# A change to a kernel

A Trainium2 kernel in raw Bass. Each change is traced through the code before it is run; then its result is given, and at the end why.

## The inputs

From the reference program:

~~~python
D_MODEL = 1024
BATCH = 1
SEQ = 1024
DEPTH = 1
CHUNK = 64
Q_BLOCK = 128
DIFF_HEADS = 4
DIFF_DH = 64
DIFF_QK_W = DIFF_HEADS * 2 * DIFF_DH
DIFF_V_W = DIFF_HEADS * 2 * DIFF_DH
GLA_HEADS = 4
GLA_DK = 64
GLA_DV = 128
GLA_QK_W = GLA_HEADS * GLA_DK
GLA_V_W = GLA_HEADS * GLA_DV
GLA_RANK = 16
GLA_GATE_NORM = 16.0
IN_WIDTHS = (DIFF_QK_W, DIFF_QK_W, DIFF_V_W,
             GLA_QK_W, GLA_QK_W, GLA_V_W, GLA_V_W, GLA_RANK,
             D_MODEL, D_MODEL)
IN_WIDTH = sum(IN_WIDTHS)
N_EXPERTS = 32
TOP_K = 4
D_FF = D_MODEL
SWIGLU_LIMIT = 7.0
SWIGLU_ALPHA = 1.702
MOE_BLOCK = 128
N_MOD = 6
EPS = 1e-6
kernel_name = 'hybrid_diffattn_gla_moe_block'
_drawn_inputs = setup_inputs
def setup_inputs(seed: int = 0) -> dict:
    key = jax.random.key(seed)
    ks = jax.random.split(key, 26)
    f32 = jnp.float32
    L, D, E, F = DEPTH, D_MODEL, N_EXPERTS, D_FF
    def nrm(k, shape, scale):
        return jax.random.normal(k, shape, f32) * scale
    return {
        'x': nrm(ks[0], (BATCH, SEQ, D), 1.0),
        'c': nrm(ks[1], (BATCH, D), 1.0),
        'w_ada': nrm(ks[2], (L, D, N_MOD * D), D ** -0.5),
        'b_ada': nrm(ks[3], (L, N_MOD * D), 0.02),
        'norm1_g': 1.0 + nrm(ks[4], (L, D), 0.1),
        'w_in': nrm(ks[5], (L, D, IN_WIDTH), D ** -0.5),
        'lambda_q1': nrm(ks[6], (L, DIFF_DH), 0.1),
        'lambda_k1': nrm(ks[7], (L, DIFF_DH), 0.1),
        'lambda_q2': nrm(ks[8], (L, DIFF_DH), 0.1),
        'lambda_k2': nrm(ks[9], (L, DIFF_DH), 0.1),
        'diff_norm_g': 1.0 + nrm(ks[10], (L, 2 * DIFF_DH), 0.1),
        'w_alpha_up': nrm(ks[11], (L, GLA_RANK, GLA_QK_W), GLA_RANK ** -0.5),
        'b_alpha': nrm(ks[12], (L, GLA_QK_W), 0.1),
        'gla_norm_g': 1.0 + nrm(ks[13], (L, GLA_DV), 0.1),
        'w_branch_diff': nrm(ks[14], (L, DIFF_V_W, D), DIFF_V_W ** -0.5),
        'w_branch_gla': nrm(ks[15], (L, GLA_V_W, D), GLA_V_W ** -0.5),
        'w_out': nrm(ks[16], (L, D, D), D ** -0.5),
        'norm2_g': 1.0 + nrm(ks[17], (L, D), 0.1),
        'w_router': nrm(ks[18], (L, D, E), D ** -0.5),
        'b_router': nrm(ks[19], (L, E), 0.01),
        'w_gate_up': nrm(ks[20], (L, E, D, 2 * F), D ** -0.5),
        'b_gate_up': nrm(ks[21], (L, E, 2 * F), 0.01),
        'w_down': nrm(ks[22], (L, E, F, D), F ** -0.5),
        'b_down': nrm(ks[23], (L, E, D), 0.01),
        'final_norm_g': 1.0 + nrm(ks[24], (D,), 0.1),
    }
def setup_inputs(seed=0):
    import zlib
    import numpy as np
    out = dict(_drawn_inputs(seed))
    spreads = {}
    factors = {'lambda_q1': 125.968,
     'lambda_k2': 142.472,
     'b_gate_up': 8.0,
     'b_down': 8.0,
     'lambda_k1': 5.047}
    for name, (base, spread) in spreads.items():
        noise = np.random.default_rng([zlib.crc32(name.encode()), seed]).standard_normal(out[name].shape)
        drawn = base * np.exp(spread * noise) if base else spread * noise
        out[name] = jnp.asarray(drawn.astype(out[name].dtype))
    for name, factor in factors.items():
        out[name] = (out[name] * factor).astype(out[name].dtype)
    return out
~~~

## The kernel

This version passes the check below. Parts that the changes do not touch are left out, as marked.

~~~python
import math
from contextlib import ExitStack
import concourse.bass as bass
from concourse import mybir
F32 = mybir.dt.float32
F32R = mybir.dt.float32r
I32 = mybir.dt.int32
U32 = mybir.dt.uint32
ALU = mybir.AluOpType
ACT = mybir.ActivationFunctionType
AX = mybir.AxisListType.X
P = 128
D = 1024
SEQ = 1024
KT = D // P
NT = SEQ // P
# ... lines 17 to 21 left out
NE = 32
TOPK = 4
FF = 1024
EPS = 1e-6
LIMIT = 7.0
# ... lines 27 to 29 left out
N = 512
SLOTS = 2
# ... lines 32 to 36 left out
CH = 4
FC = FF // CH
FIRST_K = 6
TURN_A_K = 5
GATE_MAX = LIMIT / (1.0 + math.exp(-ALPHA * LIMIT))
PASSED = []
def wait_apart(eng, sem, value):
    eng.wait_ge(sem, value)
    eng.sem_inc(PASSED[0], 1)
class Count:
    def __init__(self, eng, sem, base=0):
        self.eng, self.sem, self.base, self.n = eng, sem, base, 0
    def inc(self, ins):
        self.n += 1
        return ins.then_inc(self.sem, 1)
# ... lines 52 to 58 left out
def three(pe, out, a, w, first, last):
    pe.matmul(out, a[0], w[0], start=first, stop=False)
    pe.matmul(out, a[0], w[1], start=False, stop=False)
    return pe.matmul(out, a[1], w[0], start=False, stop=last)
def phase_modulate(nc, m):
    sem, sb = m.sem, m.scoped
# ... lines 65 to 72 left out
        cols = sb(ctx, "small_columns", [P, SMALL], F32)
        csig = sb(ctx, "csig", [P, KT], F32)
        more = sb(ctx, "wada_more", [P, 2, 2, N], F32)
# ... lines 76 to 81 left out
        one = sb(ctx, "one_column", [P, 1], F32)
        pt = m.psum(ctx, "pt0", [P, TURNED, SEQ])
        pv = m.psum(ctx, "pv0", [P, 2, N])
        ps = pv[:, 1, P:P + SMALL]
# ... lines 86 to 94 left out
        summed = sem("m_summed")
# ... lines 96 to 101 left out
        kept = sem("m_kept")
# ... lines 103 to 287 left out
    sem, sb = m.sem, m.scoped
    with ExitStack() as ctx:
        raw = m.win_raw
# ... lines 291 to 296 left out
        ps = m.psum(ctx, "ps1", [P, 4, N])
# ... lines 298 to 305 left out
        stored = [sem(f"p_stored{i}") for i in range(4)]
# ... lines 307 to 355 left out
            def piece(q, k):
                if k == 0 and q:
                    act.wait_ge(raw_in[q % 2], 16 * ((q + 1) // 2))
                act.activation(wH[:, q % 2, k], raw[:, q % 2, k], ACT.Copy).then_inc(hi, 1)
# ... lines 360 to 378 left out
            def piece(q, k):
                dve.wait_ge(hi, q * KT + k + 1)
                dve.tensor_tensor(wL[:, q % 2, k], raw[:, q % 2, k], wH[:, q % 2, k].bitcast(F32), ALU.subtract).then_inc(lo, 1)
# ... lines 382 to 444 left out
    sem, sb = m.sem, m.scoped
    G = 4
    with ExitStack() as ctx:
        raw = sb(ctx, "wg_raw", [P, KT, P], F32)
# ... lines 449 to 453 left out
        bias = sb(ctx, "a_bias", [P, 2, SEQ], F32)
# ... lines 455 to 460 left out
        at = sb(ctx, "a_at", [P, SEQ], F32)
        aT = sb(ctx, "a_aT", [P, SEQ], F32)
        sq = sb(ctx, "a_sq", [P, DV], F32)
        kept = sb(ctx, "a_kept", [P, 2 * NT, DV], F32)
# ... lines 465 to 474 left out
        on = at[:].rearrange("p (b j n) -> p b j n", b=2, j=G)
# ... lines 476 to 479 left out
        once_in = sem("a_once_in")
# ... lines 481 to 492 left out
        turned = sem("a_turned")
# ... lines 494 to 501 left out
        hi = sem("a_hi")
        lo = sem("a_lo")
# ... lines 504 to 513 left out
        U = 2 * NT
# ... lines 515 to 843 left out
    sem, sb = m.sem, m.scoped
# ... lines 845 to 869 left out
        kept = sb(ctx, "g_kept", [P, NT, HEADS, DV], F32)
        on = sb(ctx, "g_on", [P, 2, HEADS, DV], F32)
# ... lines 872 to 877 left out
        once_in = sem("g_once_in")
# ... lines 879 to 899 left out
        gated = sem("g_gated")
        summed = sem("g_summed")
# ... lines 902 to 1153 left out
    sem, sb = m.sem, m.scoped
    with ExitStack() as ctx:
        raw = m.wb_raw
# ... lines 1157 to 1161 left out
        ps = m.psum(ctx, "ps3", [P, 2, 2, N])
# ... lines 1163 to 1168 left out
        summed = sem("b_summed")
# ... lines 1170 to 1258 left out
def routing_tiles(m, ctx, name, rank_ps=None):
    r, sb, sem = Memory(), m.scoped, m.sem
# ... lines 1261 to 1268 left out
    r.at = sb(ctx, name + "_at", [P, TOPK, NE], F32)
# ... lines 1270 to 1272 left out
    r.ps = m.psum(ctx, name + "_ps", [P, 4, P])
# ... lines 1274 to 1304 left out
        ins = dve.tensor_tensor(m.so_far[:, t], m.so_far[:, t - 1], r.mask[:, b], ALU.add)
    else:
        ins = dve.tensor_copy(m.so_far[:, t], r.mask[:, b])
# ... lines 1308 to 1317 left out
        ins = dve.scalar_tensor_tensor(out=r.wc[:, b], in0=r.hot[:, b, k], scalar=w[:, k:k + 1], in1=r.wc[:, b], op0=ALU.mult, op1=ALU.add)
# ... lines 1319 to 1360 left out
def phase_out(nc, m):
    sem, sb = m.sem, m.scoped
    with ExitStack() as ctx:
        more = sb(ctx, "wo_raw", [P, 4 - OUT_AHEAD, D], F32)
        raw = [m.wo_ahead[:, k] if k < OUT_AHEAD else more[:, k - OUT_AHEAD] for k in range(4)]
# ... lines 1366 to 1368 left out
        x2 = sb(ctx, "o_x2", [P, 2, D], F32)
# ... lines 1370 to 1375 left out
        ps = m.psum(ctx, "ps4", [P, 2, D])
# ... lines 1377 to 1382 left out
        zeros = zero[:].unsqueeze(1).to_broadcast([P, 4, D // 4])
# ... lines 1384 to 1388 left out
        zero_out = sem("o_zero_out")
        once_in = sem("o_once_in")
# ... lines 1391 to 1406 left out
        stored = [sem(f"o_stored{i}") for i in range(2)]
        block = ctx.enter_context(nc.Block())
        @block.sync
        def _(sp):
# ... lines 1411 to 1419 left out
            sp.dma_start(wr[:], m.w_router[0].rearrange("(k p) n -> p k n", p=P)).then_inc(once_in, 16)
            sp.dma_start(br[:], m.b_router.to_broadcast([P, NE])).then_inc(once_in, 16)
            for t in range(NT):
# ... lines 1423 to 1438 stand in the diff
                act.wait_ge(raw_in[k % 4], 16 * (k // 4 + 1))
                act.activation(wH[:, k], raw[k % 4], ACT.Copy).then_inc(whi, 1)
# ... lines 1441 to 1556 left out
def phase_route(nc, m):
    sem, sb = m.sem, m.scoped
    ROWS = MAX_ROUNDS + 2
    with ExitStack() as ctx:
# ... lines 1561 to 1570 left out
        row = sb(ctx, "r_row", [1, 4, ROWS], F32)
        row2 = sb(ctx, "r_row2", [1, 8, ROWS], F32)
        braw = sb(ctx, "r_braw", [P, FF], F32)
        pq = sb(ctx, "r_pq", [P, 1], F32)
        pqi = sb(ctx, "r_pqi", [P, 2], I32)
        pc = m.psum(ctx, "pc5", [P, N])
# ... lines 1577 to 1582 stand in the diff
        cummed = sem("r_cummed")
        rows_in = sem("r_rows_in")
        rows_out = sem("r_rows_out")
# ... lines 1586 to 1592 stand in the diff
        def _(sp):
            for j in range(4):
                sp.dma_start(braw[j * NE:(j + 1) * NE], m.b_gate_up[0, :, (j // 2) * FF:(j // 2 + 1) * FF]).then_inc(bias_raw, 16)
            for c in range(2):
                for half in range(2):
# ... lines 1598 to 1606 stand in the diff
            c.step(pool.iota(ridi[:], [[1, ROWS]], base=0, channel_multiplier=0))
# ... lines 1608 to 1627 left out
        def _(pe):
# ... lines 1629 to 1635 left out
                ins = pe.matmul(ptab[0:1, j * ROWS:(j + 1) * ROWS], m.ones[0:NE, 0:1], rv[:, j], start=True, stop=True)
# ... lines 1637 to 1642 stand in the diff
# ... lines 1643 to 1682 left out
            for j in range(4):
                v.inc(dve.tensor_copy(m.table[:, :, j], row2[:, j]))
# ... lines 1685 to 1690 stand in the diff
                v.inc(dve.tensor_tensor(low, braw[j * NE:(j + 1) * NE], low.bitcast(F32), ALU.subtract))
# ... lines 1692 to 1696 left out
def load_gu(m, sp, e, c, b, half, done):
    w = m.w_gate_up[0].rearrange("e (k p) (g n) -> e p k g n", p=P, g=2)
    k = slice(half * (KT // 2), (half + 1) * (KT // 2))
    for g in range(2):
        src = w[bass.ds(e, 1), :, k, g, c * FC:(c + 1) * FC].rearrange("a p k n -> p (a k) n")
        sp.dma_start(m.gu_raw[:, b, k, g], src).then_inc(done, 16)
def load_dn(m, sp, e, c, b, done):
# ... lines 1704 to 1728 stand in the diff
        ys = sb(ctx, "e_y", [P, D], F32)
        warm = sb(ctx, "e_warm", [P, 1], F32)
        dest = sb(ctx, "e_dest", [P, 2, SLOTS, 2], I32)
        p_gu = m.psum(ctx, "e_pgu", [P, 2, 2, FC])
        p_dn = m.psum(ctx, "e_pdn", [P, SLOTS, D])
# ... lines 1734 to 1747 stand in the diff
        pick_used = sem("e_pick_used")
        activated = sem("e_activated")
        a_turned = sem("e_a_turned")
        a_hi_done = sem("e_a_hi_done")
        a_lo_done = sem("e_a_lo_done")
        dn_done = sem("e_dn_done")
        x_hi_done = sem("e_x_hi_done")
        x_lo_done = sem("e_x_lo_done")
        x1_hi_done = sem("e_x1_hi_done")
        x1_lo_done = sem("e_x1_lo_done")
        x_turned = sem("e_x_turned")
        xT_done = sem("e_xT_done")
        dest_kept = sem("e_dest_kept")
        y_out = sem("e_y_out")
        once_in = sem("e_once_in")
        scattered = m.scattered
# ... lines 1764 to 1766 left out
        def expert_of(eng, r):
            return entry(eng, r, 0, NE - 1)
        def rounds(eng, body):
            n = eng.value_load(m.rounds[0:1, 0:1], min_val=1, max_val=MAX_ROUNDS)
            with eng.Fori(0, n) as r:
                U = eng.snap(entry(eng, r, 3, 4 * (MAX_ROUNDS * SLOTS)))
                two = entry(eng, r, 2, 1)
                with eng.If(two > 0):
                    body(r, U, True)
                with eng.Else():
                    body(r, U, False)
            return eng.snap(entry(eng, n - 1, 3, 4 * (MAX_ROUNDS * SLOTS)) + 4 + 4 * entry(eng, n - 1, 2, 1)), n
        def units(two):
            slots = (1, 0) if two else (0,)
# ... lines 1781 to 1788 stand in the diff
                    body()
            else:
                body()
        @block.sync
        def _(sp):
            def gu(e, c, b, half):
# ... lines 1795 to 1804 stand in the diff
            def body(r, U, two, final=False):
                here = expert_of(sp, r)
# ... lines 1807 to 1815 stand in the diff
                            gu(here if c == 0 else there, (c + 3) % CH, (c + 1) % 2, half)
                        else:
                            sp.sem_inc(gu_in[(c + 1) % 2][half], 32)
                    wait_apart(sp, dn_lo_done, KD * q4 + KD * (c + 1))
                    if c < 2 or not final:
# ... lines 1821 to 1829 stand in the diff
                U = sp.snap(entry(sp, r, 3, 4 * (MAX_ROUNDS * SLOTS)))
                two = entry(sp, r, 2, 1)
# ... lines 1832 to 1835 left out
            U = sp.snap(entry(sp, end, 3, 4 * (MAX_ROUNDS * SLOTS)))
            two = entry(sp, end, 2, 1)
            with sp.If(two > 0):
                body(end, U, True, True)
            with sp.Else():
                body(end, U, False, True)
# ... lines 1842 to 1855 stand in the diff
                at = entry(pool, r, 1, NE * LIST - GROUP)
                pool.dma_start(rows[:], m.lists[bass.ds(at, GROUP), :].rearrange("(s p) c -> p s c", p=P)).then_inc(rows_in, 16)
# ... lines 1858 to 1894 left out
        def _(pe):
# ... lines 1896 to 1908 left out
            def turn_a(n):
                pe.wait_ge(activated, n + 2)
                pe.wait_ge(a_lo_done, n + 1)
# ... lines 1912 to 1918 stand in the diff
                    pe.wait_ge(y_out, blocks)
# ... lines 1920 to 1927 stand in the diff
                if half == 0:
                    pe.wait_ge(gathered[s], 16)
                for k in range(4):
                    kk = 4 * half + k
                    ins = pe.transpose(p_dn[:, s, kk * P:(kk + 1) * P], xg[:, s, kk * P:(kk + 1) * P], m.ident[:])
                ins.then_inc(x_turned, 1)
# ... lines 1934 to 1971 stand in the diff
# ... lines 1972 to 1975 left out
            def dn_piece(r, c, j):
# ... lines 1977 to 1979 left out
                act.activation(dn_hi[:, b, j], dn_raw[:, b, j], ACT.Copy).then_inc(dn_hi_done, 1)
            def stage_x(r, i):
# ... lines 1982 to 2006 stand in the diff
            act.activation(warm[:], m.eps[:], ACT.Gelu_apprx_sigmoid)
            for s in (1, 0):
                for half in range(2):
                    act.wait_ge(x_turned, 2 * (1 - s) + half + 1)
                    act.activation(xT[:, s, 4 * half:4 * half + 4].rearrange("p k n -> p (k n)"), p_dn[:, s, half * N:(half + 1) * N], ACT.Copy).then_inc(xT_done, 1)
                if s:
                    high_x1(0)
# ... lines 2014 to 2025 stand in the diff
                        todo = [("g", 1), ("g", 2), ("g", 3)]
                    if s == 1 or not two:
                        act.wait_ge(hidden, n + 2)
                    def piece():
                        if todo:
# ... lines 2031 to 2065 stand in the diff
                b = c % 2
                dve.wait_ge(gu_hi_done, count + 1)
                dve.tensor_tensor(gu_lo[:, b, 2 * j:2 * j + 2], gu_raw[:, b, 2 * j:2 * j + 2].rearrange("p k g n -> p k (g n)"),
                                  gu_hi[:, b, 2 * j:2 * j + 2].bitcast(F32), ALU.subtract).then_inc(gu_lo_done, 1)
            def dn_piece(count, c, j):
# ... lines 2071 to 2111 stand in the diff
            choose(0)
            for j in range(QG):
                gu_piece(j, 0, j)
            low_x1(0)
# ... lines 2116 to 2126 stand in the diff
                        todo = [("g", 1), ("g", 2), ("g", 3)]
                    def piece():
                        if todo:
                            kind, j = todo.pop(0)
                            if kind == "d":
# ... lines 2132 to 2168 stand in the diff
        nrm = sb(ctx, "c_nrm", [P, NT, 4], F32)
# ... lines 2170 to 2175 stand in the diff
        rooted = sem("c_rooted")
        rstd = sem("c_rstd")
        done = sem("c_done")
# ... lines 2179 to 2181 left out
        def _(sp):
            for t in range(NT):
                b = t % 2
# ... lines 2185 to 2196 stand in the diff
                ins.then_inc(biased, 1)
        @block.vector
        def _(dve):
            def scale(t):
# ... lines 2201 to 2203 left out
                dve.wait_ge(rstd, t + 1)
# ... lines 2205 to 2218 stand in the diff
        @block.scalar
# ... lines 2220 to 2230 left out
def build(nc, x, c, w_ada, b_ada, norm1_g, w_in, lambda_q1, lambda_k1, lambda_q2, lambda_k2, diff_norm_g, w_alpha_up, b_alpha,
          gla_norm_g, w_branch_diff, w_branch_gla, w_out, norm2_g, w_router, b_router, w_gate_up, b_gate_up, w_down, b_down,
          final_norm_g, out):
    with ExitStack() as ctx:
# ... lines 2235 to 2241 left out
        def dram(name, shape, dt=F32):
            return nc.dram_tensor(name, shape, dt, kind="Internal").ap()
        m.by_token = dram("proj_by_token", [4, SEQ, N])
# ... lines 2245 to 2254 stand in the diff
            phase_sems.append(nc.alloc_semaphore(name))
            return phase_sems[-1]
# ... lines 2257 to 2260 left out
        m.sem = sem
        m.scoped = lambda c, name, shape, dt: c.enter_context(nc.sbuf_tensor(name, shape, dt))
        m.psum = lambda c, name, shape: c.enter_context(nc.psum_tensor(name, shape, F32))
        sb = lambda name, shape, dt: m.scoped(ctx, name, shape, dt)
        m.gate2 = sb("gate2", [P, D], F32)
        m.ident = sb("ident", [P, P], F32)
        m.eps = sb("eps", [P, 1], F32)
        m.cols = sb("norm_cols", [P, 2], F32)
        m.csil = sb("silu_c", [P, KT], F32)
        m.wcT = sb("weights_transposed", [NE, NT, P], F32)
        m.table = sb("rounds", [1, MAX_ROUNDS + 2, 4], I32)
        m.rounds = sb("round_count", [1, 2], I32)
        vectors = ExitStack()
        m.mod = m.scoped(vectors, "mod", [P, 3 * D], F32)
        with ExitStack() as merged:
            with ExitStack() as scope:
                with ExitStack() as normed:
# ... lines 2278 to 2285 left out
                    scope.enter_context(nc.sbuf_tensor("right_pad", [P, 24], F32, side="right"))
# ... lines 2287 to 2293 left out
                m.wb_raw = ahead.enter_context(nc.sbuf_tensor("wb_raw", [P, 2, 2, HEADS, P], F32, side="right"))
# ... lines 2295 to 2303 left out
            def right(name, shape, dt):
                return routing.enter_context(nc.sbuf_tensor(name, shape, dt, side="right"))
# ... lines 2306 to 2313 left out
        vectors.close()
# ... lines 2315 to 2321 stand in the diff
            m.xg = m.scoped(raw, "e_xg", [P, SLOTS, D], F32)
            m.rows = m.scoped(raw, "e_rows", [P, SLOTS, LIST_WORDS], I32)
            kept = [nc.alloc_semaphore(f"e_kept{i}") for i in range(10)]
# ... lines 2325 to 2330 left out
            phase_sems.extend(kept)
# ... lines 2332 to 2337 stand in the diff
_INS = ["x", "c", "w_ada", "b_ada", "norm1_g", "w_in", "lambda_q1", "lambda_k1", "lambda_q2", "lambda_k2", "diff_norm_g",
# ... lines 2339 to 2355 left out
~~~

## The check

Each version is built for the chip and then run in the instruction-level simulator with its race detector on. The run must end, and the outputs must be finite and agree with the reference within bounds. A version can fail by a data race, a semaphore race, a deadlock, NaN or inf, wrong values, a read of memory that it has not written, or a refusal by the build. The simulator fills memory that was never written with NaN and refuses most reads of bytes that still belong to an earlier tile. The race detector takes semaphore waits and drains, with what follows from them, as order. Queue order serves between TensorE's matmuls and transposes, except in the row-tile case below; on another engine it does not order a compute instruction's write after an earlier compute instruction's read, whatever the distance. It also counts as data races, when nothing orders them, two engines on one PSUM bank and 32-partition quadrant, reads included; two matmuls from different row tiles of one tiling mode into one bank and quadrant; and two Pool instructions in which different Q7 cores both read or both write the same 16 partitions, the cores being counted from each operand's start partition. A wait on an engine's compute instruction covers its earlier compute instructions. Most reads of SBUF or PSUM bytes last written under another tensor's name are refused, padding included.

## Change 1, to the kernel above

~~~diff
--- before.py
+++ after.py
@@ -1423,16 +1423,18 @@
                 rows = slice(t * P, (t + 1) * P)
                 if t == 0:
                     sp.wait_ge(zeroed, 1)
+                sp.dma_start(m.y_sum[rows, :].rearrange("p (a n) -> p a n", a=4), zeros).then_inc(zero_out, 16)
+                if t == 0:
                     sp.dma_start(m.y_sum[SEQ:SEQ + P, :].rearrange("p (a n) -> p a n", a=4), zeros).then_inc(zero_out, 16)
                 sp.wait_ge(added, t + 1)
-                sp.dma_start(m.y_sum[rows, :], x2[:, t % 2]).then_inc(stored[t % 2], 16)
+                sp.dma_start(m.x2[rows, :], x2[:, t % 2]).then_inc(stored[t % 2], 16)
                 if t + 2 < NT:
                     sp.dma_start(xt[:, t % 2], m.x[0, (t + 2) * P:(t + 3) * P, :]).then_inc(x_in[t % 2], 16)
                 sp.wait_ge(h2_done, t + 1)
                 sp.dma_start(m.h2[rows, :], h2[:, t % 2]).then_inc(stored[t % 2], 16)
             for b in range(2):
                 sp.wait_ge(stored[b], 32 * (NT // 2))
-            sp.wait_ge(zero_out, 16)
+            sp.wait_ge(zero_out, 16 * (NT + 1))
         @block.scalar
         def _(act):
             for k in range(KT):
@@ -1577,6 +1579,7 @@
         pw = m.psum(ctx, "pw5", [P, N])
         ptab = m.psum(ctx, "pt5", [P, N])
         pe_of = m.psum(ctx, "pe5", [P, N])
+        pb = m.psum(ctx, "pb5", [P, 2 * KT, NE])
         pool_set = sem("r_pool_set")
         filled = sem("r_filled")
         cum_in = sem("r_cum_in")
@@ -1586,7 +1589,7 @@
         xg_set = sem("r_xg_set")
         bias_raw = sem("r_bias_raw")
         bias_up = sem("r_bias_up")
-        bias_kept = sem("r_bias_kept")
+        bias_turned = sem("r_bias_turned")
         bias_hi = sem("r_bias_hi")
         block = ctx.enter_context(nc.Block())
         @block.sync
@@ -1598,9 +1601,6 @@
                     load_gu(m, sp, 0, c, c, half, m.gu_in[c][half])
                 load_dn(m, sp, 0, c, c, m.dn_in[c])
             sp.wait_ge(bias_up, 1)
-            for j in range(2):
-                sp.dma_start(m.hidden_bias[:, j * FF:(j + 1) * FF], braw[2 * j * NE:(2 * j + 1) * NE]).then_inc(bias_kept, 16)
-            sp.wait_ge(bias_kept, 32)
         @block.gpsimd
         def _(pool):
             c = Count(pool, pool_set)
@@ -1637,6 +1637,11 @@
             pe.matmul(pe_of[:, 0:ROWS], m.ones[0:NE, :], rv[:, 0], start=True, stop=True)
             pe.matmul(ptab[0:1, 4 * ROWS:4 * ROWS + 1], m.ones[0:NE, 0:1], cnt[:, 0:1], start=True, stop=True).then_inc(rows_out, 1)
             turn_weights(pe, m, r, LAST, 0)
+            pe.wait_ge(bias_up, 1)
+            for j in range(2 * KT):
+                rows = slice(j // KT * 2 * NE, (j // KT * 2 + 1) * NE)
+                ins = pe.transpose(pb[:, j], braw[rows, j % KT * P:(j % KT + 1) * P], m.ident[rows, rows])
+            ins.then_inc(bias_turned, 1)
         @block.vector
         def _(dve):
             v = Count(dve, r.vec)
@@ -1685,6 +1690,8 @@
             v.inc(dve.tensor_copy(m.rounds[:, 0:1], ptab[0:1, 4 * ROWS:4 * ROWS + 1]))
             v.step(dve.tensor_scalar(m.rounds[:, 1:2], ptab[0:1, 4 * ROWS:4 * ROWS + 1], -1.0, None, ALU.add))
             keep_weights(dve, m, r, LAST, 0)
+            dve.wait_ge(bias_turned, 1)
+            v.inc(dve.tensor_copy(m.bias_cols[:].rearrange("p e j -> p j e"), pb[:]))
             dve.wait_ge(bias_hi, 1)
             for j in (1, 3):
                 low = m.bias_hl[j * NE:(j + 1) * NE]
@@ -1704,25 +1711,23 @@
     w = m.w_down[0].rearrange("e (k p) n -> e p k n", p=P)
     kd = FC // P
     sp.dma_start(m.dn_raw[:, b], w[bass.ds(e, 1), :, c * kd:(c + 1) * kd, :].rearrange("a p k n -> p (a k) n")).then_inc(done, 16)
-def load_bias(m, sp, e, c, b, done):
-    w = m.hidden_bias.rearrange("e (g n) -> e g n", g=2)
-    sp.dma_start(m.gu_bias[:, b], w[bass.ds(e, 1), :, c * FC:(c + 1) * FC].to_broadcast([P, 2, FC])).then_inc(done, 16)
 def phase_experts(nc, m):
     sem, sb = m.sem, m.scoped
     KD = FC // P
     QG = 4
     with ExitStack() as ctx:
-        gu_raw, dn_raw, bias, pick = m.gu_raw, m.dn_raw, m.gu_bias, m.pick
+        gu_raw, dn_raw, pick = m.gu_raw, m.dn_raw, m.pick
         gu_hi = sb(ctx, "e_gu_hi", [P, 2, KT, 2 * FC], F32R)
         gu_lo = sb(ctx, "e_gu_lo", [P, 2, KT, 2 * FC], F32R)
         dn_hi = sb(ctx, "e_dn_hi", [P, 2, KD, D], F32R)
         dn_lo = sb(ctx, "e_dn_lo", [P, 2, KD, D], F32R)
         xg, rows = m.xg, m.rows
         xT = sb(ctx, "e_xT", [P, SLOTS, KT, P], F32)
-        x_hi = sb(ctx, "e_x_hi", [P, SLOTS, KT, P], F32R)
-        x_lo = sb(ctx, "e_x_lo", [P, SLOTS, KT, P], F32R)
-        a_hi = sb(ctx, "e_a_hi", [P, KD, P], F32R)
-        a_lo = sb(ctx, "e_a_lo", [P, KD, P], F32R)
+        x_hi = sb(ctx, "e_x_hi", [P, KT, SLOTS, P], F32R)
+        x_lo = sb(ctx, "e_x_lo", [P, KT, SLOTS, P], F32R)
+        a_hi = sb(ctx, "e_a_hi", [P, 2, 2, P], F32R)
+        a_lo = sb(ctx, "e_a_lo", [P, 2, 2, P], F32R)
+        bcol = sb(ctx, "e_bias", [P, 2 * KT], F32)
         gb = sb(ctx, "e_gb", [P, 2, FC], F32)
         sg = sb(ctx, "e_sg", [P, FC], F32)
         av = sb(ctx, "e_act", [P, FC], F32)
@@ -1734,14 +1739,13 @@
         p_at = m.psum(ctx, "e_pat", [P, N])
         p_xt = m.psum(ctx, "e_pxt", [P, N])
         gu_in, dn_in, gathered, rows_in = m.gu_in, m.dn_in, m.gathered, m.rows_in
-        bias_in = [sem(f"e_bias_in{i}") for i in range(2)]
+        bias_set = sem("e_bias_set")
         gu_hi_done = sem("e_gu_hi_done")
         gu_lo_done = sem("e_gu_lo_done")
         dn_hi_done = sem("e_dn_hi_done")
         dn_lo_done = sem("e_dn_lo_done")
         hidden = sem("e_hidden")
         x_half_used = sem("e_x_half_used")
-        with_bias = sem("e_with_bias")
         up_clamped = sem("e_up_clamped")
         swished = sem("e_swished")
         picked = sem("e_picked")
@@ -1781,8 +1785,6 @@
             seq = [(c, s) for c in range(CH) for s in slots]
             for l, (c, s) in enumerate(seq):
                 yield l, c, s, s == 0, seq[l - 1]
-        def by_pe(two, c):
-            return not two or c == 0
         def after_first(eng, r, l, body):
             if l == 0:
                 with eng.If(r > 0):
@@ -1795,10 +1797,6 @@
                 load_gu(m, sp, e, c, b, half, gu_in[b][half])
             def dn(e, c, b):
                 load_dn(m, sp, e, c, b, dn_in[b])
-            def bs(e, c, b):
-                load_bias(m, sp, e, c, b, bias_in[b])
-            for b in range(2):
-                sp.sem_inc(bias_in[b], 16)
             for half in range(2):
                 wait_apart(sp, gu_lo_done, (half + 1) * QG // 2)
                 gu(0, 2, 0, half)
@@ -1807,9 +1805,6 @@
                 there = None if final else expert_of(sp, r + 1)
                 q4 = sp.snap(4 * r)
                 for c in range(CH):
-                    if two and c < CH - 1:
-                        wait_apart(sp, with_bias, U + 2 * c + 2)
-                        bs(here, c + 1, (c + 1) % 2)
                     for half in range(2):
                         wait_apart(sp, gu_lo_done, QG * q4 + QG * (c + 1) + (half + 1) * QG // 2)
                         if c == 0 or not final:
@@ -1821,9 +1816,6 @@
                         dn(here if c < 2 else there, (c + 2) % CH, c % 2)
                     else:
                         sp.sem_inc(dn_in[c % 2], 16)
-                if not two:
-                    sp.sem_inc(bias_in[0], 16)
-                    sp.sem_inc(bias_in[1], 32)
             n = sp.value_load(m.rounds[0:1, 0:1], min_val=1, max_val=MAX_ROUNDS)
             end = sp.value_load(m.rounds[0:1, 1:2], min_val=0, max_val=MAX_ROUNDS)
             with sp.Fori(0, end) as r:
@@ -1842,14 +1834,14 @@
             wait_apart(sp, gu_lo_done, 16 * n + 4)
             sp.dma_start(m.c_bd, m.b_down[0]).then_inc(once_in, 16)
             sp.dma_start(m.c_gf, m.final_g.rearrange("(a d) -> a d", a=1).to_broadcast([P, D])).then_inc(once_in, 16)
-            wait_apart(sp, once_in, 32)
+            for t in range(2):
+                sp.dma_start(m.c_x2[:, t], m.x2[t * P:(t + 1) * P, :]).then_inc(once_in, 16)
+            wait_apart(sp, once_in, 64)
             for half in range(2):
                 wait_apart(sp, gu_in[0][half], 64 * n + 64)
                 wait_apart(sp, gu_in[1][half], 64 * n + 32)
             for b in range(2):
                 wait_apart(sp, dn_in[b], 32 * n + 16)
-            wait_apart(sp, bias_in[0], 16 * n + 16)
-            wait_apart(sp, bias_in[1], 32 * n + 16)
         @block.gpsimd
         def _(pool):
             def fetch(r):
@@ -1912,7 +1904,7 @@
                 for k in range(KD):
                     ins = pe.transpose(p_at[:, k * P:(k + 1) * P], av[:, k * P:(k + 1) * P], m.ident[:])
                 ins.then_inc(a_turned, 1)
-            def down(n, q, blocks, c, s):
+            def down(n, b, q, blocks, c):
                 pe.wait_ge(a_lo_done, n + 2)
                 pe.wait_ge(dn_lo_done, KD * q + KD)
                 if c == 0:
@@ -1920,8 +1912,19 @@
                 for half in range(2):
                     cols = slice(half * N, (half + 1) * N)
                     for k in range(KD):
-                        ins = three(pe, p_dn[:, s, cols], (a_hi[:, k], a_lo[:, k]), (dn_hi[:, c % 2, k, cols], dn_lo[:, c % 2, k, cols]),
+                        ins = three(pe, p_dn[:, 0, cols], (a_hi[:, b, k], a_lo[:, b, k]), (dn_hi[:, c % 2, k, cols], dn_lo[:, c % 2, k, cols]),
                                     c == 0 and k == 0, c == CH - 1 and k == KD - 1)
+                ins.then_inc(dn_done, 1)
+            def down_both(n, b, q, blocks, c, t):
+                pe.wait_ge(a_lo_done, n + 2)
+                pe.wait_ge(dn_lo_done, KD * q + t + 1)
+                if c == 0 and t == 0:
+                    pe.wait_ge(y_out, blocks)
+                for s in (1, 0):
+                    for half in range(2):
+                        cols = slice(half * N, (half + 1) * N)
+                        ins = three(pe, p_dn[:, s, cols], (a_hi[:, b, s], a_lo[:, b, s]), (dn_hi[:, c % 2, t, cols], dn_lo[:, c % 2, t, cols]),
+                                    c == 0 and t == 0, c == CH - 1 and t == KD - 1)
                 ins.then_inc(dn_done, 1)
             for i in range(4):
                 s, half = 1 - i // 2, i % 2
@@ -1934,38 +1937,56 @@
             def body(r, U, two):
                 B = pe.snap(U // 4)
                 q4 = pe.snap(4 * r)
+                def second(n, l, c, t):
+                    if two:
+                        down_both(n, l % 2, q4 + c, B + 2, c, t)
+                    else:
+                        down(n, l % 2, q4 + c, B + 2, c)
                 for l, c, s, last, (pc, ps) in units(two):
                     n = U + l
+                    t = 1 - s
                     pe.wait_ge(up_clamped, n + 1)
-                    if c == 0 and s == 1:
-                        pe.wait_ge(x1_lo_done, r + 1)
                     for k in range(KT):
-                        if c == 0 and s == 0 and k % (KT // 2) == 0:
+                        if l == 0 and k % (KT // 2) == 0:
                             pe.wait_ge(x_lo_done, 2 * r + 2 * k // KT + 1)
-                        if k == (TURN_A_K if l else 3):
-                            after_first(pe, r, l, lambda: turn_a(n - 1))
+                            if two:
+                                pe.wait_ge(x1_lo_done, 2 * r + 2 * k // KT + 1)
+                        if l and not two and k == TURN_A_K:
+                            turn_a(n - 1)
                         if k == FIRST_K and s == 0 and c >= 2:
                             turn_x(r + 1, 2 * c - 3)
                         if (s == 1 or not two) and k % 2 == 0:
                             pe.wait_ge(gu_lo_done, QG * q4 + QG * c + k // 2 + 1)
-                        if k == KT // 2 and by_pe(two, c):
-                            if l == 0:
-                                pe.wait_ge(picked, 2 * r + 2)
+                        if not two:
+                            if k == KT // 2:
+                                if l == 0:
+                                    pe.wait_ge(picked, 2 * r + 2)
+                                for g in range(2):
+                                    ins = pe.matmul(p_gu[:, l % 2, g], pick[:, g], m.bias_hl[:, c * FC:(c + 1) * FC], start=False, stop=False)
+                                if c == CH - 1:
+                                    ins.then_inc(pick_used, 1)
+                            ins = three(pe, p_gu[:, l % 2].rearrange("p g n -> p (g n)"), (x_hi[:, k, 0], x_lo[:, k, 0]),
+                                        (gu_hi[:, c % 2, k], gu_lo[:, c % 2, k]), k == 0, k == KT - 1)
+                        else:
                             for g in range(2):
-                                ins = pe.matmul(p_gu[:, l % 2, g], pick[:, g], m.bias_hl[:, c * FC:(c + 1) * FC], start=False, stop=False)
-                            if (c, s) == ((0, 0) if two else (CH - 1, 0)):
-                                ins.then_inc(pick_used, 1)
-                        ins = three(pe, p_gu[:, l % 2].rearrange("p g n -> p (g n)"), (x_hi[:, s, k], x_lo[:, s, k]),
-                                    (gu_hi[:, c % 2, k], gu_lo[:, c % 2, k]), k == 0, k == KT - 1)
+                                cols = slice(g * FC + t * P, g * FC + (t + 1) * P)
+                                ins = three(pe, p_gu[:, l % 2, g], (gu_hi[:, c % 2, k, cols], gu_lo[:, c % 2, k, cols]),
+                                            (x_hi[:, k].rearrange("p s n -> p (s n)"), x_lo[:, k].rearrange("p s n -> p (s n)")),
+                                            k == 0 and g == 0, k == KT - 1)
                         if c == CH - 1 and last and k == KT // 2 - 1:
                             ins.then_inc(x_half_used, 1)
                     ins.then_inc(hidden, 1)
-                    after_first(pe, r, l, lambda: down(n - 1, q4 + (pc if l else -1), B + 2, pc, ps))
+                    if l:
+                        second(n - 1, l - 1, pc, 1 - ps)
                     if s == 0 and c in (1, 2):
                         turn_x(r + 1, 2 * c - 2)
-            total, n = rounds(pe, body)
-            turn_a(total - 1)
-            down(total - 1, 4 * n - 1, 0, CH - 1, 0)
+                if two:
+                    pe.sem_inc(a_turned, 2 * CH)
+                    pe.sem_inc(pick_used, 1)
+                else:
+                    turn_a(n)
+                second(n, l, c, t)
+            rounds(pe, body)
         @block.scalar
         def _(act):
             def gu_piece(r, c, j):
@@ -1982,25 +2003,38 @@
                 count = 4 * r + i
                 act.wait_ge(x_turned, count + 1)
                 act.activation(xT[:, 1 - i // 2, 4 * (i % 2):4 * (i % 2) + 4].rearrange("p k n -> p (k n)"), p_xt[:], ACT.Copy).then_inc(xT_done, 1)
-            def swish(n, parity, on_pe):
-                if on_pe:
-                    act.wait_ge(hidden, n + 3)
-                    act.wait_ge(activated, n + 1)
-                    act.activation(sg[:], p_gu[:, parity, 0], ACT.Gelu_apprx_sigmoid).then_inc(swished, 1)
+            def swish(n, l, r, two, tile):
+                act.wait_ge(hidden, n + 3)
+                act.wait_ge(activated, n + 1)
+                if two:
+                    act.wait_ge(bias_set, r + 1)
+                    act.activation(sg[:], p_gu[:, l % 2, 0], ACT.Gelu_apprx_sigmoid, bias=bcol[:, tile:tile + 1])
+                    act.activation(gb[:, 0], p_gu[:, l % 2, 1], ACT.Identity, bias=bcol[:, KT + tile:KT + tile + 1]).then_inc(swished, 1)
                 else:
-                    act.wait_ge(with_bias, n + 3)
-                    act.activation(sg[:], gb[:, 0], ACT.Gelu_apprx_sigmoid).then_inc(swished, 1)
+                    act.activation(sg[:], p_gu[:, l % 2, 0], ACT.Gelu_apprx_sigmoid).then_inc(swished, 1)
             def high_x(r, half):
                 act.wait_ge(xT_done, 4 * r + 4 + half)
                 k = slice(half * (KT // 2), (half + 1) * (KT // 2))
-                act.activation(x_hi[:, 0, k], xT[:, 0, k], ACT.Copy).then_inc(x_hi_done, 1)
+                act.activation(x_hi[:, k, 0], xT[:, 0, k], ACT.Copy).then_inc(x_hi_done, 1)
             def high_x1(r):
                 act.wait_ge(xT_done, 4 * r + 3)
-                act.activation(x_hi[:, 1], xT[:, 1], ACT.Copy).then_inc(x1_hi_done, 1)
-            def high_a(n):
-                act.wait_ge(a_turned, n + 1)
-                act.wait_ge(dn_done, n + 2)
-                act.activation(a_hi[:].rearrange("p k n -> p (k n)"), p_at[:, 0:FC], ACT.Copy).then_inc(a_hi_done, 1)
+                act.activation(x_hi[:, :, 1], xT[:, 1], ACT.Copy).then_inc(x1_hi_done, 2)
+            def high_x1_half(r, half):
+                k = slice(half * (KT // 2), (half + 1) * (KT // 2))
+                act.wait_ge(xT_done, 4 * r + 3)
+                act.activation(x_hi[:, k, 1], xT[:, 1, k], ACT.Copy).then_inc(x1_hi_done, 1)
+            def high_a(n, l, two):
+                if two:
+                    act.wait_ge(activated, n + 2)
+                else:
+                    act.wait_ge(a_turned, n + 1)
+                act.wait_ge(dn_done, n + 1)
+                act.activation(a_hi[:, l % 2].rearrange("p k n -> p (k n)"), av[:] if two else p_at[:, 0:FC], ACT.Copy).then_inc(a_hi_done, 1)
+            def evacuate(n, s, blocks, kept):
+                act.wait_ge(dn_done, n + 3)
+                act.wait_ge(scattered, 16 * blocks + 16)
+                act.wait_ge(dest_kept, kept)
+                act.activation(ys[:], p_dn[:, s], ACT.Copy, scale=dest[:, 0, s, 1:2].bitcast(F32)).then_inc(y_out, 1)
             act.sem_inc(xT_done, 1)
             for j in range(QG):
                 gu_piece(0, 0, j)
@@ -2014,12 +2048,15 @@
             high_x(0, 0)
             high_x(0, 1)
             def body(r, U, two):
+                B = act.snap(U // 4)
                 act.activation(warm[:], m.eps[:], ACT.Gelu_apprx_sigmoid)
                 for l, c, s, last, (pc, ps) in units(two):
                     n = U + l
                     nc_, nr = ((c + 1) % CH, r + (c == CH - 1))
                     if not two:
                         todo = [("g", 0), ("g", 1), ("g", 2), ("g", 3), ("d", 0), ("d", 1)]
+                        if c == CH - 1:
+                            todo = todo[0:2] + todo[4:6] + todo[2:4]
                     elif s == 1:
                         todo = [("g", 0), ("d", 0), ("d", 1)]
                     else:
@@ -2031,35 +2068,43 @@
                             kind, j = todo.pop(0)
                             if kind == "d":
                                 if j == 0:
-                                    act.wait_ge(dn_done, n + 1)
+                                    act.wait_ge(dn_done, n if two and c else n + 1)
                                 dn_piece(r, c, j)
                             else:
                                 gu_piece(nr, nc_, j)
                     piece()
                     if l:
-                        swish(n - 1, (l - 1) % 2, by_pe(two, pc))
+                        swish(n - 1, l - 1, r, two, KD * pc + 1 - ps)
                         piece()
                         piece()
-                    after_first(act, r, l, lambda: high_a(n - 1))
+                        high_a(n - 1, l - 1, two)
                     if s == 0 and c >= 2:
                         stage_x(r + 1, 2 * c - 3)
-                    if (c, s) == ((CH - 1, 0) if two else (CH - 2, 0)):
+                    if not two and c == CH - 2:
                         high_x1(r + 1)
                     if (c, s) == (CH - 1, 0):
                         act.wait_ge(x_half_used, r + 2)
                         high_x(r + 1, 0)
+                        if two:
+                            high_x1_half(r + 1, 0)
                         piece()
-                        act.wait_ge(hidden, n + 3)
+                        swish(n, l, r, two, KD * c + 1 - s)
                         high_x(r + 1, 1)
-                        swish(n, l % 2, by_pe(two, c))
+                        high_a(n, l, two)
+                        if two:
+                            high_x1_half(r + 1, 1)
+                    if l == 1:
+                        after_first(act, r, 0, lambda: evacuate(n - 2, 0, B - 1, 2 * r))
                     while todo:
                         piece()
                     if s == 0 and c in (1, 2):
                         if c == 1:
-                            act.wait_ge(x1_lo_done, r + 1)
+                            act.wait_ge(x1_lo_done, 2 * r + 2)
                         stage_x(r + 1, 2 * c - 2)
+                if two:
+                    evacuate(n, 1, B, 2 * r + 2)
             total, n = rounds(act, body)
-            high_a(total - 1)
+            evacuate(total - 1, 0, act.snap(total // 4) - 1, 2 * n)
         @block.vector
         def _(dve):
             def gu_piece(count, c, j):
@@ -2071,41 +2116,30 @@
                 b = c % 2
                 dve.wait_ge(dn_hi_done, count + 1)
                 dve.tensor_tensor(dn_lo[:, b, j], dn_raw[:, b, j], dn_hi[:, b, j].bitcast(F32), ALU.subtract).then_inc(dn_lo_done, 1)
-            def with_biases(n, c, parity, r):
-                dve.wait_ge(hidden, n + 3)
-                dve.wait_ge(bias_in[c % 2], r * 32 + (16 * (c // 2) + 32) if c % 2 else r * 16 + 32)
-                dve.tensor_tensor(gb[:], p_gu[:, parity], bias[:, c % 2], ALU.add).then_inc(with_bias, 1)
-                dve.wait_ge(with_bias, n + 3)
-                dve.tensor_scalar(gb[:, 1], gb[:, 1], 1.0 - LIMIT, 1.0 + LIMIT, ALU.max, ALU.min).then_inc(up_clamped, 1)
-            def activate(n, parity, on_pe):
+            def activate(n, l, two):
                 dve.wait_ge(swished, n + 1)
-                if on_pe:
-                    dve.tensor_scalar(gb[:, 1], p_gu[:, parity, 1], 1.0 - LIMIT, 1.0 + LIMIT, ALU.max, ALU.min).then_inc(up_clamped, 1)
-                    dve.sem_inc(with_bias, 1)
+                dve.tensor_scalar(gb[:, 1], gb[:, 0] if two else p_gu[:, l % 2, 1], 1.0 - LIMIT, 1.0 + LIMIT, ALU.max, ALU.min).then_inc(up_clamped, 1)
                 dve.wait_ge(up_clamped, n + 3)
                 dve.scalar_tensor_tensor(out=av[:], in0=sg[:], scalar=GATE_MAX, in1=gb[:, 1], op0=ALU.min, op1=ALU.mult).then_inc(activated, 1)
             def low_x1(r):
-                dve.wait_ge(x1_hi_done, r + 1)
-                dve.tensor_tensor(x_lo[:, 1], xT[:, 1], x_hi[:, 1].bitcast(F32), ALU.subtract).then_inc(x1_lo_done, 1)
+                dve.wait_ge(x1_hi_done, 2 * r + 2)
+                dve.tensor_tensor(x_lo[:, :, 1], xT[:, 1], x_hi[:, :, 1].bitcast(F32), ALU.subtract).then_inc(x1_lo_done, 2)
+            def low_x1_half(r, half):
+                k = slice(half * (KT // 2), (half + 1) * (KT // 2))
+                dve.wait_ge(x1_hi_done, 2 * r + half + 1)
+                dve.tensor_tensor(x_lo[:, k, 1], xT[:, 1, k], x_hi[:, k, 1].bitcast(F32), ALU.subtract).then_inc(x1_lo_done, 1)
             def low_x(r, half):
                 k = slice(half * (KT // 2), (half + 1) * (KT // 2))
                 dve.wait_ge(x_hi_done, 2 * r + half + 1)
-                dve.tensor_tensor(x_lo[:, 0, k], xT[:, 0, k], x_hi[:, 0, k].bitcast(F32), ALU.subtract).then_inc(x_lo_done, 1)
-            def low_a(n):
+                dve.tensor_tensor(x_lo[:, k, 0], xT[:, 0, k], x_hi[:, k, 0].bitcast(F32), ALU.subtract).then_inc(x_lo_done, 1)
+            def low_a(n, l, two):
                 dve.wait_ge(a_hi_done, n + 1)
-                dve.tensor_tensor(a_lo[:].rearrange("p k n -> p (k n)"), p_at[:, 0:FC], a_hi[:].rearrange("p k n -> p (k n)").bitcast(F32),
-                                  ALU.subtract).then_inc(a_lo_done, 1)
+                dve.tensor_tensor(a_lo[:, l % 2].rearrange("p k n -> p (k n)"), av[:] if two else p_at[:, 0:FC],
+                                  a_hi[:, l % 2].rearrange("p k n -> p (k n)").bitcast(F32), ALU.subtract).then_inc(a_lo_done, 1)
             def choose(r):
                 for g in range(2):
                     rows_ = slice(g * 2 * NE, (g + 1) * 2 * NE)
                     dve.tensor_copy(pick[rows_, g], m.pick_of[rows_, bass.ds(r, 1)].to_broadcast([2 * NE, P])).then_inc(picked, 1)
-            def evacuate(n, s, blocks, kept):
-                dve.wait_ge(dn_done, n + 3)
-                dve.wait_ge(scattered, 16 * blocks + 16)
-                dve.wait_ge(dest_kept, kept)
-                dve.scalar_tensor_tensor(out=ys[:], in0=p_dn[:, s], scalar=dest[:, 0, s, 1:2].bitcast(F32), in1=m.gate2[:], op0=ALU.mult,
-                                         op1=ALU.mult).then_inc(y_out, 1)
-            dve.sem_inc(with_bias, 2)
             dve.sem_inc(up_clamped, 2)
             dve.sem_inc(activated, 1)
             dve.sem_inc(a_lo_done, 1)
@@ -2116,11 +2150,17 @@
             low_x(0, 0)
             low_x(0, 1)
             def body(r, U, two):
-                B = dve.snap(U // 4)
+                if two:
+                    here = expert_of(dve, r)
+                    dve.tensor_copy(bcol[:], m.bias_cols[:, bass.ds(here, 1), :].rearrange("p a j -> p (a j)")).then_inc(bias_set, 1)
+                else:
+                    dve.sem_inc(bias_set, 1)
                 for l, c, s, last, (pc, ps) in units(two):
                     n = U + l
                     if not two:
                         todo = [("g", 0), ("g", 1), ("g", 2), ("g", 3), ("d", 0), ("d", 1)]
+                        if c == CH - 1:
+                            todo = todo[0:2] + todo[4:6] + todo[2:4]
                     elif s == 1:
                         todo = [("g", 0), ("d", 0), ("d", 1)]
                     else:
@@ -2132,37 +2172,35 @@
                                 dn_piece(8 * r + KD * c + j, c, j)
                             else:
                                 gu_piece(16 * r + QG * (c + 1) + j, c + 1, j)
-                    if l and not by_pe(two, pc):
-                        with_biases(n - 1, pc, (l - 1) % 2, r)
                     piece()
                     if l:
-                        activate(n - 1, (l - 1) % 2, by_pe(two, pc))
+                        activate(n - 1, l - 1, two)
                         piece()
-                    after_first(dve, r, l, lambda: low_a(n - 1))
-                    if (c, s) == ((CH - 1, 0) if two else (CH - 2, 0)):
+                        low_a(n - 1, l - 1, two)
+                    if not two and c == CH - 2:
                         low_x1(r + 1)
                     if (c, s) == (CH - 1, 0):
+                        piece()
                         low_x(r + 1, 0)
-                        if not by_pe(two, c):
-                            with_biases(n, c, l % 2, r)
+                        if two:
+                            low_x1_half(r + 1, 0)
+                        else:
+                            piece()
+                        activate(n, l, two)
                         low_x(r + 1, 1)
-                        activate(n, l % 2, by_pe(two, c))
+                        low_a(n, l, two)
+                        if two:
+                            low_x1_half(r + 1, 1)
                         dve.wait_ge(pick_used, r + 1)
                         choose(r + 1)
-                    if l == 1:
-                        after_first(dve, r, 0, lambda: evacuate(n - 2, 0, B - 1, 2 * r))
                     while todo:
                         piece()
-                if two:
-                    evacuate(n - 1, 1, B, 2 * r + 2)
-            total, n = rounds(dve, body)
-            low_a(total - 1)
-            evacuate(total - 1, 0, dve.snap(total // 4) - 1, 2 * n)
+            rounds(dve, body)
 def phase_combine(nc, m):
     sem, sb = m.sem, m.scoped
     with ExitStack() as ctx:
         y = sb(ctx, "c_y", [P, 2, D], F32)
-        bd, gf = m.c_bd, m.c_gf
+        bd, gf, x2 = m.c_bd, m.c_gf, m.c_x2
         acc = sb(ctx, "c_acc", [P, 2, D], F32)
         res = sb(ctx, "c_res", [P, 2, D], F32)
         sq = sb(ctx, "c_sq", [P, D], F32)
@@ -2170,6 +2208,7 @@
         ps = m.psum(ctx, "ps7", [P, 2, D])
         y_in = [sem(f"c_y_in{i}") for i in range(2)]
         biased = sem("c_biased")
+        summed = sem("c_summed")
         gated = sem("c_gated")
         x3 = sem("c_x3")
         sumsq = sem("c_sumsq")
@@ -2185,12 +2224,13 @@
                 if t >= 2:
                     sp.wait_ge(x3, t - 1)
                 sp.dma_start(y[:, b], m.y_sum[t * P:(t + 1) * P, :]).then_inc(y_in[b], 16)
+                if t >= 2:
+                    sp.dma_start(x2[:, b], m.x2[t * P:(t + 1) * P, :]).then_inc(y_in[b], 16)
         @block.tensor
         def _(pe):
-            pe.wait_ge(gated, 1)
             for t in range(NT):
                 if t >= 2:
-                    pe.wait_ge(x3, t - 1)
+                    pe.wait_ge(summed, t - 1)
                 for half in range(2):
                     cols = slice(half * N, (half + 1) * N)
                     ins = pe.matmul(ps[:, t % 2, cols], m.wcT[:, t], bd[:, cols], start=True, stop=True)
@@ -2205,14 +2245,17 @@
                 if t >= 2:
                     dve.wait_ge(out_done[b], 16 * (t // 2))
                 dve.scalar_tensor_tensor(out=res[:, b], in0=acc[:, b], scalar=nrm[:, t, 2:3], in1=gf, op0=ALU.mult, op1=ALU.mult).then_inc(done, 1)
-            dve.tensor_tensor(bd, bd, m.gate2[0:NE], ALU.mult).then_inc(gated, 1)
             for t in range(NT):
                 b = t % 2
-                dve.wait_ge(y_in[b], 16 * (t // 2 + 1))
+                dve.wait_ge(y_in[b], 32 * (t // 2) + 16)
                 dve.wait_ge(biased, t + 1)
                 if t >= 2:
                     dve.wait_ge(done, t - 1)
-                dve.tensor_tensor(acc[:, b], y[:, b], ps[:, b], ALU.add).then_inc(x3, 1)
+                dve.tensor_tensor(acc[:, b], y[:, b], ps[:, b], ALU.add).then_inc(summed, 1)
+                dve.wait_ge(summed, t + 1)
+                dve.tensor_tensor(acc[:, b], acc[:, b], m.gate2[:], ALU.mult).then_inc(gated, 1)
+                dve.wait_ge(gated, t + 1)
+                dve.tensor_tensor(acc[:, b], acc[:, b], x2[:, b], ALU.add).then_inc(x3, 1)
                 if t:
                     scale(t - 1)
             scale(NT - 1)
@@ -2245,10 +2288,10 @@
         m.qkT = dram("qk_transposed", [2, N, SEQ])
         m.gatesT = dram("gates_transposed", [4, N, SEQ])
         m.lrT = dram("low_rank_transposed", [RANK, SEQ])
+        m.x2 = dram("residual", [SEQ, D])
         m.h2 = dram("ffn_input", [SEQ, D])
         m.lists = dram("expert_lists", [NE * LIST, LIST_WORDS], I32)
-        m.hidden_bias = dram("hidden_bias", [NE, 2 * FF])
-        m.y_sum = dram("residual_sum", [SEQ + P, D])
+        m.y_sum = dram("expert_sum", [SEQ + P, D])
         PASSED[:] = [nc.alloc_semaphore("passed")]
         phase_sems = []
         def sem(name):
@@ -2315,7 +2358,7 @@
         with ExitStack() as raw:
             m.gu_raw = m.scoped(raw, "gu_raw", [P, 2, KT, 2, FC], F32)
             m.dn_raw = m.scoped(raw, "dn_raw", [P, 2, FC // P, D], F32)
-            m.gu_bias = m.scoped(raw, "gu_bias", [P, 2, 2, FC], F32)
+            m.bias_cols = m.scoped(raw, "bias_columns", [P, NE, 2 * KT], F32)
             m.bias_hl = m.scoped(raw, "bias_hi_lo", [P, FF], F32R)
             m.pick_of = m.scoped(raw, "round_expert", [P, 64], F32)
             m.pick = m.scoped(raw, "picked_rows", [P, 2, P], F32R)
@@ -2332,6 +2375,7 @@
             routing.close()
             flat = m.gu_raw[:].rearrange("p b k g n -> p (b k g n)")
             m.c_bd, m.c_gf = flat[0:NE, 0:D], flat[:, D:2 * D]
+            m.c_x2 = flat[:, 2 * D:4 * D].rearrange("p (t n) -> p t n", t=2)
             phase_experts(nc, m)
             end_phase()
             phase_combine(nc, m)
~~~

### Trace

1. Hunks in order.
- `phase_out`: `y_sum` is zeroed per tile, `x2` goes to the new DRAM `m.x2`, and `zero_out` is awaited at 16·9.
- `phase_route`: new PSUM `pb` [128,16,32]; `bias_turned` replaces `bias_kept`; the `hidden_bias` stores go; 16 PE transposes `braw`→`pb`; a DVE copy `pb`→`m.bias_cols`.
- `load_bias`, `by_pe`, `bias_in` and `with_bias` are removed. `x_hi/x_lo` become [KT,SLOTS,P], `a_hi/a_lo` are doubled, `bcol` and `bias_set` are new.
- SP tail: two loads into `c_x2`, `once_in` awaited at 64.
- PE: `down_both`, swapped operands into `p_gu` for two-slot rounds, `sem_inc` on `a_turned` and `pick_used`.
- ACT: `swish` with bias pointers, `high_x1_half`, `high_a` from `av`, `evacuate` moved here.
- DVE: `bcol` copy, `low_x1_half`, `low_a` from `av`.
- `phase_combine`: `x2` loads on `y_in`, new `summed`, three DVE steps.
- `build`: `m.x2`, `bias_cols`, `c_x2`.

2. Space. `bias_cols` takes 2048 B where `gu_bias` took 4096. `a_hi` and `a_lo` grow by 1024 each and `bcol` adds 64, a net of +64 B per partition. Printed tensors live in the expert phase: 32768+16384+2048+4096+256+1024+8192 = 64768 (raw scope); 65536+32768+8192+16384+4096+64+2048+1024+1024+4096+36 = 135268 (phase); 4096+512+44+4096+8 = 8756 (global). The total is 208792 B against about 212992 B, before `table`, `rows` and any left-out tensors. About 4200 B remain. In the route phase `r.ps`, `pc`, `pw`, `ptab`, `pe_of` and `pb` make six printed PSUM banks of eight; lines 1270 to 1272 are left out.

3. `phase_out`. The loop issues 8 zeroing DMAs plus one at t=0, so 9·16 = 144 = `16 * (NT + 1)`. All follow `sp.wait_ge(zeroed, 1)` and name disjoint rows. `stored[b]` still receives two DMAs per tile over four tiles, 128 = `32 * (NT // 2)`, and this covers the writes to `m.x2`. The counts agree.

4. The new transposes: data. SP loads `braw[j*32:(j+1)*32]` from bias half `j // 2`, so rows 0:32 hold gate biases and rows 64:96 hold up biases. The increment of `bias_up` is left out. The removed SP stores read these same two row blocks after `sp.wait_ge(bias_up, 1)`, and PE now makes the same wait.
- j=0: `rows = slice(0, 32)`, columns 0:128, output `pb[:, 0]`, bytes 0–127.
- j=7: rows 0:32, bytes 896–1023.
- j=8: `j // KT * 2 * NE` = 64, rows 64:96, identity `m.ident[64:96, 64:96]`, bytes 1024–1151.
- j=15: rows 64:96, bytes 1920–2047.

5. The new transposes: bank. `pb` holds 16·32·4 = 2048 B per partition, the size of one bank. Each output spans 128 partitions, so all four quadrants are written by every j. The Trainium skill, "TensorE: Matmul & The Clock Gate", states that a transpose is a matmul and that the row tile follows the start partition of the SBUF operands. Trips 0–7 therefore run on the 32-row tile at partition 0 and trips 8–15 on the 32-row tile at partition 64, with identical shapes and hence one tiling mode. Does anything order j=8 after j=7? The loop body is only `ins = pe.transpose(pb[:, j], braw[rows, ...], m.ident[rows, rows])`. The single `ins.then_inc(bias_turned, 1)` comes after the loop, and there is no wait or drain inside it. Queue order is all that lies between them, and the check does not accept it across row tiles of one tiling mode that write one bank and quadrant. The Trainium skill, "PSUM — Partial Sum Buffer", states that different row tiles may not access one bank at the same time and that software must synchronise them. Bytes 896–1023 and 1024–1151 share a bank when `pb` starts on a bank boundary; the printed neighbours `pw`, `ptab` and `pe_of` are each 2048 B. This is a PSUM bank conflict on every schedule.

6. The copy out of `pb` follows `dve.wait_ge(bias_turned, 1)`, attached to the last transpose. It has one PSUM input and an SBUF output with partitions in dim 0. It writes all of `bias_cols` before the expert phase reads it.

7. Accumulation in `p_gu`, two-slot round. `p_gu[:, l % 2]` is 512 fp32, one bank. `start` holds only for `k == 0 and g == 0`, which clears the bits of the bank; g=1 uses disjoint columns and overwrites where bits are clear. In `down_both` each (s, half) has its own bank and starts at `c == 0 and t == 0`. Tile index `KD * pc + 1 - ps` gives 0 for unit 0 and 1 for unit 1, and `KD * c + 1 - s` gives 7 for unit 7, matching `cols = g*FC + t*P` of chunk c. The `start` flags and tile indices hold here.

8. ACT and DVE buffers.
- `swish(n)` writes `sg` and `gb[:, 0]` after `act.wait_ge(activated, n + 1)`, the end of `activate(n-1)`, which read both.
- `activate(n)` writes `av` after `dve.wait_ge(up_clamped, n + 3)` on its own clamp. That clamp follows `low_a(n-1)`, which waited for `a_hi_done`, so both readers of `av` are covered.
- The old wait `dn_done, n + 2` meant down(n−1). The new `n + 1` means down(n−2), the last reader of the same parity; rounds have 4 or 8 units, so parity carries over.
- The `bcol` rewrite follows the previous round's `dve.wait_ge(swished, n + 1)` for its last unit.

9. x tiles. `x1_lo_done` gains 2 per round in both branches: prologue 2, and round 0 waits for 1 and 2. Half 0 of the slots that the round reads is rewritten after `x_half_used`, half 1 after `swish` has waited for `hidden, n + 3`. The increments of 2 on compute instructions (`then_inc(x1_hi_done, 2)`) depart from the usual 1; nothing printed shows a refusal, and this stays an open, lesser risk.

10. `evacuate` on ACT. At l=1 it follows `high_a(n-1)` and waits for the previous round's last down, which PE issues at the end of that round. PE's first down of the round waits for `y_out, blocks` only after the gate matmuls of l=1, so `hidden` has been raised and no cycle forms. `dn_done, n + 3` keeps the read of `p_dn` apart from the matmuls, and `scattered` guards `ys`.

11. `c_x2` is elements 2048:4096 of `gu_raw`, clear of `c_bd` and `c_gf`. It is loaded after `gu_lo_done, 16 * n + 4`, and `once_in` reaches 4·16 = 64. In the combine phase `y_in[0]` waits are 16 at t=0, 48 at t=2 and 112 at t=6, each the full count issued. The refill of `x2[:, b]` follows `sp.wait_ge(x3, t - 1)`, and the three DVE steps are chained by `summed` and `gated`. The result is (sum + bias)·gate2 + x2, as before.

12. Weighing. The counts, values and buffers traced in steps 3, 6 and 8 to 11 hold. A build refusal over space or the increment of 2 is possible but not shown by the printed lines. The conflict in step 5 is certain on every schedule and lies in `phase_route`, ahead of anything in the expert phase. The forecast is a data race reported between the transposes from rows 0:32 and those from rows 64:96 into the bank of `pb`.

Verdict before the run: it fails with a data race (chance of passing: 7 in 100).

### Result

The version failed with a data race.

~~~text
PsumBankConflict: PSUM bank conflict (core 0): PE WRITE(pb5) and the earlier PE WRITE(pb5) both use PSUM bank 6, partitions 0-31, and nothing orders them: the earlier instruction is PE instruction #3736 and engine PE is only synchronized with PE instructions through #3721. PSUM collision: two Tensor Engine matmuls from different row tiles (stationary operands at SBUF partitions 0 and 64, tiling mode 32x128) write the same PSUM bank quadrant (partitions 0-127 and 0-127) without ordering. The PE array runs different row tiles of one tiling mode concurrently; on trn2 this is NRT error 1004 (PSUM_COLLISION) at 4 or more fp32 columns per matmul and silently wrong sums at 1-2 columns.
Prior Instruction I-8016 :  PE Matmult out=[dt.float32@pb5_set+224:[[512, 128], [1, 32]]] in=[dt.float32@ident_set:[[128, 32], [1, 32]], dt.float32@r_braw_set+896:[[1024, 32], [1, 128]]] start_tensor_calc=True stop_tensor_calc=True is_transpose=True tile_size=(32, 128) tile_position=(0, 0) 
Current Instruction I-8017 :  PE Matmult out=[dt.float32@pb5_set+256:[[512, 128], [1, 32]]] in=[dt.float32@ident_set+8256:[[128, 32], [1, 32]], dt.float32@r_braw_set+65536:[[1024, 32], [1, 128]]] start_tensor_calc=True stop_tensor_calc=True is_transpose=True tile_size=(32, 128) tile_position=(64, 0) 
~~~

## Why change 1 failed

Another version passed the same check. Against the failing version:

~~~diff
--- before.py
+++ after.py
@@ -1579,7 +1579,7 @@
         pw = m.psum(ctx, "pw5", [P, N])
         ptab = m.psum(ctx, "pt5", [P, N])
         pe_of = m.psum(ctx, "pe5", [P, N])
-        pb = m.psum(ctx, "pb5", [P, 2 * KT, NE])
+        pb = m.psum(ctx, "pb5", [P, 2, 2 * KT, NE])
         pool_set = sem("r_pool_set")
         filled = sem("r_filled")
         cum_in = sem("r_cum_in")
@@ -1640,7 +1640,7 @@
             pe.wait_ge(bias_up, 1)
             for j in range(2 * KT):
                 rows = slice(j // KT * 2 * NE, (j // KT * 2 + 1) * NE)
-                ins = pe.transpose(pb[:, j], braw[rows, j % KT * P:(j % KT + 1) * P], m.ident[rows, rows])
+                ins = pe.transpose(pb[:, j // KT, j % KT], braw[rows, j % KT * P:(j % KT + 1) * P], m.ident[rows, rows])
             ins.then_inc(bias_turned, 1)
         @block.vector
         def _(dve):
@@ -1691,7 +1691,7 @@
             v.step(dve.tensor_scalar(m.rounds[:, 1:2], ptab[0:1, 4 * ROWS:4 * ROWS + 1], -1.0, None, ALU.add))
             keep_weights(dve, m, r, LAST, 0)
             dve.wait_ge(bias_turned, 1)
-            v.inc(dve.tensor_copy(m.bias_cols[:].rearrange("p e j -> p j e"), pb[:]))
+            v.inc(dve.tensor_copy(m.bias_cols[:].rearrange("p e (g j) -> p g j e", g=2), pb[:, :, 0:KT]))
             dve.wait_ge(bias_hi, 1)
             for j in (1, 3):
                 low = m.bias_hl[j * NE:(j + 1) * NE]
@@ -1972,7 +1972,7 @@
                                 cols = slice(g * FC + t * P, g * FC + (t + 1) * P)
                                 ins = three(pe, p_gu[:, l % 2, g], (gu_hi[:, c % 2, k, cols], gu_lo[:, c % 2, k, cols]),
                                             (x_hi[:, k].rearrange("p s n -> p (s n)"), x_lo[:, k].rearrange("p s n -> p (s n)")),
-                                            k == 0 and g == 0, k == KT - 1)
+                                            k == 0 and g == 0, k == KT - 1 and g == 1)
                         if c == CH - 1 and last and k == KT // 2 - 1:
                             ins.then_inc(x_half_used, 1)
                     ins.then_inc(hidden, 1)
~~~

The message names the pair: I-8016 writes `pb5_set+224` with `tile_position=(0, 0)`, and I-8017 writes `pb5_set+256` with `tile_position=(64, 0)`. At 32 elements a trip these are j=7 and j=8 of `pe.transpose(pb[:, j], braw[rows, ...], m.ident[rows, rows])`, where `rows` jumps from 0:32 to 64:96. `pb` as `[P, 2 * KT, NE]` is 16·32·4 = 2048 B, all in bank 6, and each output covers 128 partitions. The loop holds no wait; `pe.wait_ge(bias_up, 1)` comes before it and `then_inc(bias_turned, 1)` after it.

The rule comes from the Trainium skill, "PSUM — Partial Sum Buffer", and the message repeats it: two row tiles of one tiling mode must not write one bank and quadrant unless software orders them. The passing kernel had no such transposes; it stored the biases to `hidden_bias` by DMA.

The passing version makes `pb` `[P, 2, 2 * KT, NE]`, 4096 B, and writes `pb[:, j // KT, j % KT]`. Trips 0–7 fill bytes 0–1023 and trips 8–15 bytes 2048–3071, one bank further on; the copy reads `pb[:, :, 0:KT]` to match. This cures the fault, since the row tiles no longer share a bank. A chip would likely be harmed (not run): that page measured error 1004 from 4 fp32 columns per matmul, and these write 32.

The trace in hindsight. Step 5 decided it, naming j=7 and j=8, partitions 0 and 64, and the single bank, as the message reports. The passing version also sets the stop flag of the `p_gu` matmuls only at `g == 1`; that line is in the expert phase and has no part in this message, and it leaves step 7 untested with the old flag.

Step 5 assumed that `pb` starts on a bank boundary; the message puts both writes in bank 6. Step 4 rested on the left-out increment of `bias_up`, and step 2 on left-out tensors and PSUM tiles. The result settles both open doubts about the build: the failing version was built, so space sufficed and `then_inc(x1_hi_done, 2)` was not refused. The passing version keeps those increments, which settles the simulator only; on a chip, not run.

To carry over. When added matmuls or transposes of one tiling mode take operands from different 32-partition starts in one loop, work out the bytes of each PSUM output and check that no two row tiles write one bank and quadrant, or that a wait or an explicit drain stands at the switch.
